# Two-layer fp32 network: gated FFNs, conv and attention mixers, memory cross-attention

A Trainium2 kernel in Tile, and a series of changes to it. Each change is traced through the code, then its result is given.

The fp32 operands of the projections and the attention scores are each split into a high and a low `F32R` part, and TensorE accumulates the partial products in PSUM tiles of the tags `acc` and `sc`; in the lines printed, `tr` tiles take transposes and column sums. `Stream` loads weight chunks into `raw` and splits them into `whi` and `wlo` on ScalarE and VectorE, ahead of the matmuls. `Order.run` fixes the order in which the code writes instructions: it keeps a modelled time `t`, calls fillers in deque order after adding their cost, and pops timed tasks once they are due. In the first `ffn`, from the end of `gates`, `pe.kept` and `ws.pin` pin many instructions with `tc.keep_in_program_order`, and the gate and up results wait in `w1` tiles (8 slots) until `spread` writes the norm scale and `known` releases the waiting evacuations. Tracked data dependencies and slot releases order the rest.

## The inputs

The reference program's inputs, by name, type and shape:

~~~text
x: float32 [1, 256, 1024]
mem: float32 [1, 256, 1024]
ffn1_norm: float32 [2, 1024]
ffn1_w_gate: float32 [2, 1024, 2816]
ffn1_w_up: float32 [2, 1024, 2816]
ffn1_w_down: float32 [2, 2816, 1024]
mix_norm: float32 [2, 1024]
ev_w_in: float32 [1, 1024, 2304]
ev_conv_w: float32 [1, 3, 512]
ev_sinks: float32 [1, 8]
ev_w_out: float32 [1, 1024, 1024]
od_w_in: float32 [1, 1024, 2048]
od_w_out: float32 [1, 1024, 1024]
rel_bias: float32 [32, 8]
xa_norm: float32 [2, 1024]
xa_w_q: float32 [2, 1024, 512]
xa_w_kv: float32 [2, 1024, 1024]
xa_w_o: float32 [2, 512, 1024]
mem_norm: float32 [1024]
ffn2_norm: float32 [2, 1024]
ffn2_w_gate: float32 [2, 1024, 2816]
ffn2_w_up: float32 [2, 1024, 2816]
ffn2_w_down: float32 [2, 2816, 1024]
final_norm: float32 [1024]
~~~

## The kernel

This version passes the check below. Parts that the changes do not touch are left out, as marked.

~~~python
import heapq
import math
from collections import deque
from contextlib import ExitStack
from itertools import chain
import numpy as np
import concourse.bacc as bacc
import concourse.bass as bass
import concourse.tile as tile
from concourse import mybir
from concourse.bass_utils import run_bass_kernel_spmd
from concourse.masks import make_identity
F32 = mybir.dt.float32
F32R = mybir.dt.float32r
AF = mybir.ActivationFunctionType
ALU = mybir.AluOpType
AX = mybir.AxisListType
PSUM = bass.MemoryType.PSUM
DRAM = bass.MemoryType.DRAM
P = 128
D = 1024
KT = D // P
S = 256
FF = 2816
FT = FF // P
DEPTH = 2
EPS = 1e-6
NEG = -1e30
BUCKETS = 32
MAX_DIST = 128
WINDOW = 128
WARM = 8
BLK = 8
CHUNK = 16
SIDE = 4
FIRST = KT * SIDE
STEP = S + SIDE * P
NTILES = 4 * (2 * KT * FT + FT * KT) + KT * 18 + KT * KT + KT * 16 + KT * KT + 2 * (KT * 12 + 4 * KT)
NORMS = ["ffn1_norm", "mix_norm", "xa_norm", "ffn2_norm"]
VCOL = {(n, l): (i * DEPTH + l) * KT for i, n in enumerate(NORMS) for l in range(DEPTH)}
# ... lines 41 to 43 left out
NVEC = VCOL["sinks"] + 8
class Stream:
    AHEAD_BLOCKS = 4
    AHEAD_CHUNKS = 3
    BUFS = 5
    def __init__(self, nc, pool, first, src):
        self.nc, self.pool, self.first, self.src = nc, pool, first, src
        self.order = []
        self.raw, self.split = {}, {}
        self.n_loaded = FIRST // BLK
        self.n_split = 0
        self.due = deque()
        self.n_due = 0
        self.fine = False
        self.part = None
        self.ahead = 2
        self.pin = None
    def _raw(self):
        return self.pool.tile([P, CHUNK * P], F32, name="raw", bufs=4)
    def load_first(self, x, xT):
        rows = []
        for k in range(KT):
            if k % 2 == 0:
                t = self.raw[k // 2] = self._raw()
            o = k % 2 * STEP
            if k % 2 == 0 and k > 0:
                self.nc.sync.dma_start(x[:, k:k + 2], xT[:, k:k + 2])
            cuts = (0, S + P, STEP) if k == 0 else (0, STEP) if k == 1 else (S, STEP)
            for i, j in zip(cuts, cuts[1:]):
                (self.nc.scalar if k == 1 else self.nc.sync).dma_start(t[:, o + i:o + j], self.first[k][:, i:j])
            rows.append(t[:, o:o + S] if k < 2 else x[:, k])
        self.nc.sync.dma_start(x[:, :2], xT[:, :2])
        return rows
    def chunk_of(self, b):
        if b * BLK < FIRST:
            return b, (S, STEP + S)
        c, o = divmod(b * BLK - FIRST, CHUNK)
        return FIRST // BLK + c, (o * P, (o + BLK // 2) * P)
    def _load_to(self, n):
        while self.n_loaded < min(n, FIRST // BLK + (NTILES - FIRST) // CHUNK):
            c = self.n_loaded
            t = self.raw[c] = self._raw()
            self.nc.sync.dma_start(t, self.src[c - FIRST // BLK])
            self.n_loaded += 1
    def _due_to(self, n):
        while self.n_due < min(n, NTILES // BLK):
            self.due.append(self.n_due)
            self.n_due += 1
    def begin(self):
# ... lines 93 to 95 left out
        hi = self.pool.tile([P, BLK * P], F32R, name="whi", bufs=self.BUFS)
        lo = self.pool.tile([P, BLK * P], F32R, name="wlo", bufs=self.BUFS)
        self.split[b] = (hi, lo)
        self.split.pop(b - self.BUFS, None)
        self.n_split = b + 1
        return hi, lo, self.raw[c], left, right
    def piece(self, block, i, j):
        hi, lo, raw, left, right = block
        o = left + i * P if i < BLK // 2 else right + (i - BLK // 2) * P
        src, at = raw[:, o:o + (j - i) * P], slice(i * P, j * P)
        for ins in (self.nc.scalar.activation(hi[:, at], src, AF.Copy),
                    self.nc.vector.tensor_tensor(lo[:, at], src, hi[:, at].bitcast(F32), op=ALU.subtract)):
            if self.pin:
                self.pin(ins)
    def step(self):
        if self.part:
            self.piece(self.part, BLK // 2, BLK)
            self.part = None
        elif self.due:
            self.part = self.begin()
            self.piece(self.part, 0, BLK // 2)
    def fill(self):
        if self.part:
            self.step()
        if not self.due:
            return
        block = self.begin()
        cuts = (0, BLK // 2, BLK) if self.fine else (0, BLK)
        for i, j in zip(cuts, cuts[1:]):
            self.piece(block, i, j)
    def flush(self):
        while self.due or self.part:
            self.fill()
    def take(self, name, layer, row, col, n=1, rows=1):
        i = len(self.order)
        for k in range(n):
            at = k % 2 * P
            self.order.append((name, layer, row, col + k * P, 1) if n == 1 else
                              (name, layer, row, col + 2 * at + k // 2, 2) if rows == 1 else
                              (name, layer, row + at, col + k // 2, 2))
        b, o = divmod(i, BLK)
        assert o + n <= BLK and n in (1, 4)
        self._load_to(self.chunk_of(b)[0] + 1 + self.AHEAD_CHUNKS)
        self._due_to(b + 1 + self.ahead)
        while self.n_split <= b:
            self.fill()
        if self.part and self.n_split == b + 1 and o + n > BLK // 2:
            self.step()
        hi, lo = self.split[b]
        return hi[:, o * P:(o + n) * P], lo[:, o * P:(o + n) * P]
class Order:
    def __init__(self):
        self.t = 0.0
        self.tasks = []
        self.n = 0
        self.kept = False
    def after(self, delay, fn, cost):
        heapq.heappush(self.tasks, (self.t + delay, self.n, fn, cost))
        self.n += 1
    def run(self, fillers):
        fillers = deque(fillers)
        while self.tasks or fillers:
            if self.tasks and self.tasks[0][0] <= self.t:
                self._task()
                continue
            ready = fillers[0][0]() if fillers else math.inf
            if ready <= self.t or (fillers and not self.tasks):
                _, fn, cost = fillers.popleft()
                self.t = max(self.t, ready if ready < math.inf else self.t)
                self.t += cost
                fn()
            elif self.tasks and self.tasks[0][0] <= ready:
                self.t = self.tasks[0][0]
                self._task()
            else:
                self.t = ready
    def _task(self):
        _, _, fn, cost = heapq.heappop(self.tasks)
        self.t += cost
        fn()
def always():
    return 0.0
def paired(t):
    return t.rearrange("p (b a) -> p a b", b=2)
def halves(t):
    return t.rearrange("p (b a) -> p b a", b=2)
def unpaired(ps):
    return ps.rearrange("p (a b) -> p b a", b=2)
class Split:
    def __init__(self, t):
        v = t.rearrange("p (b m a) -> p b m a", b=2, m=2)
        self.v, self.hi, self.lo = v, v[:, :, 0], v[:, :, 1]
        self.both = paired(t)
        self.high, self.low = self.both[:, :P], self.both[:, P:]
def build(nc, tc, ctx, a):
    consts = ctx.enter_context(tc.tile_pool(name="consts", bufs=1))
    wpool = ctx.enter_context(tc.tile_pool(name="wpool", bufs=1))
    act = ctx.enter_context(tc.tile_pool(name="act", bufs=1))
    psum = ctx.enter_context(tc.tile_pool(name="psum", bufs=1, space=PSUM))
    dram = ctx.enter_context(tc.tile_pool(name="dram", bufs=1, space=DRAM))
    def acc_tile():
        return psum.tile([P, 512], F32, name="acc", bufs=4)
    def sc_tile():
        return psum.tile([P, 512], F32, name="sc", bufs=2)
    def tr_tile():
        return psum.tile([P, 512], F32, name="tr", bufs=2)
    def w1():
        return act.tile([P, S], F32, name="w1", bufs=8)
    def w2():
        return act.tile([P, 512], F32, name="w2", bufs=6)
    def p2():
        return act.tile([P, 512], F32R, name="p2", bufs=4)
    x = consts.tile([P, KT, S], F32, name="x")
    vecs = consts.tile([P, NVEC], F32, name="vecs")
    warm = consts.tile([P, P], F32, name="warm")
# ... lines 211 to 215 left out
    ident = consts.tile([P, P], F32, name="ident")
    make_identity(nc, ident)
    ones = consts.tile([P, 1], F32, name="ones")
    nc.gpsimd.memset(ones, 1.0)
    mhalf = consts.tile([P, 2], F32, name="mhalf")
    nc.gpsimd.memset(mhalf, -0.5)
    nc.scalar.activation(act.tile([P, 2], F32, name="ms", bufs=2), warm[:, :2], AF.Silu)
# ... lines 223 to 226 left out
    def col(key, k):
        c = VCOL[key] + k
        return vecs[:, c:c + 1]
    class Normed:
        pass
    def new_normed(key, name, n_bufs, keep=False):
        n = Normed()
        n.key = key
        n.x = [None] * KT
        n.name, n.n_bufs = name, n_bufs
        n.acc = None
        n.ready = False
        n.waiting = []
        n.keep = keep
        return n
    def normed_tile(n, k, src, stream=None):
        g = col(n.key, k)
        n.x[k] = x2 = Split(act.tile([P, 2 * S], F32R, name=n.name, bufs=n.n_bufs))
        nc.scalar.activation(x2.hi, halves(src), AF.Copy, scale=g)
        nc.vector.scalar_tensor_tensor(x2.lo, halves(src), g, x2.hi.bitcast(F32), op0=ALU.mult, op1=ALU.subtract)
        if stream is not None:
            squares(n, k, stream)
    def keep(ins):
        return tc.keep_in_program_order(ins) if pe.kept else ins
    def squares(n, k, stream, pairs=KT - 2):
        if k < pairs:
            if k % 2 == 0:
                return
            sq = w2()
            keep(nc.scalar.activation(sq, stream[:, k - 1:k + 1].rearrange("p k s -> p (k s)"), AF.Square))
            if k == 1:
                n.acc = sq
            else:
                keep(nc.vector.tensor_tensor(n.acc, n.acc, sq, op=ALU.add))
            if k == pairs - 1:
                two, n.acc = n.acc, act.tile([P, S], F32, name="sqacc", bufs=2)
                keep(nc.vector.tensor_tensor(n.acc, two[:, :S], two[:, S:], op=ALU.add))
        else:
            sq = act.tile([P, S], F32, name="sq", bufs=1)
            nc.scalar.activation(sq, stream[:, k], AF.Square)
            nc.vector.tensor_tensor(n.acc, n.acc, sq, op=ALU.add)
    def norm_scale(n, delay=2300, unpin=False, wide=True, turn=True):
        def sums():
            pt = tr_tile()
            ms = act.tile([P, 2], F32, name="ms", bufs=2)
            for t in range(2):
                part = n.acc[:, t * P:(t + 1) * P]
                if turn:
                    nc.tensor.transpose(pt[:, t * P:(t + 1) * P], part, ident)
                else:
                    keep(nc.tensor.matmul(pt[:, t:t + 1], part, ones, start=True, stop=True))
            if turn:
                nc.vector.tensor_reduce(ms, halves(pt[:, :S]), axis=AX.X, op=ALU.add)
            keep(nc.vector.tensor_scalar(ms, ms if turn else pt[:, :2], 1.0 / D, EPS, op0=ALU.mult, op1=ALU.add))
            n.rcol = act.tile([P, 2], F32, name="rcolm" if n.keep else "rcol", bufs=1 if n.keep else 2)
            nc.gpsimd.tensor_tensor(n.rcol, ms, mhalf, op=ALU.pow)
            pe.after(*((2900 if pe.kept else 2200, spread, 120) if wide else (1400, known, 0)))
        def spread():
            pt = tr_tile()
            for t in range(2):
                keep(nc.tensor.transpose(pt[:, t * P:(t + 1) * P], n.rcol[:, t:t + 1].to_broadcast([P, P]), ident))
            n.rbc = act.tile([P, S], F32, name="rbcm" if n.keep else "rbc", bufs=1 if n.keep else 2)
            keep(nc.scalar.activation(n.rbc, pt[:, :S], AF.Copy))
            known()
        def known():
            n.ready = True
            ws.fine = False
            if unpin and not pe.kept:
                ws.pin = None
            n.pending = len(n.waiting)
            for i, fn in enumerate(n.waiting):
                pe.after(i * 2000, fn, 0) if pe.kept else fn()
            n.waiting = []
        pe.after(delay, sums, 250)
    def when_scaled(n, fn):
        if n.ready:
            fn()
        else:
            n.waiting.append(fn)
    def mm(ps, w, x2, start, stop):
        keep(nc.tensor.matmul(ps, w[0], x2.both, start=start, stop=False))
        keep(nc.tensor.matmul(ps[:, :S], w[1], x2.high, start=False, stop=stop))
    def mm_narrow(ps, w, x2, start, stop):
        nc.tensor.matmul(ps[:, :S], w[0], x2.high, start=start, stop=False)
        nc.tensor.matmul(ps[:, :S], w[0], x2.low, start=False, stop=False)
        nc.tensor.matmul(ps[:, :S], w[1], x2.high, start=False, stop=stop)
    def join(out, ps):
        keep(nc.scalar.activation(halves(out), unpaired(ps[:, S:]), AF.Copy))
        keep(nc.vector.tensor_tensor(halves(out), unpaired(ps[:, :S]), halves(out), op=ALU.add))
        return out
    def group(name, layer, c, n, evac, scaled=True):
        cell = []
        def part(ks):
            def go():
                if ks[0] == 0:
                    cell.append(acc_tile())
                ps = cell[0]
                for k in ks:
                    mm_narrow(ps, ws.take(name, layer, k * P, c), n.x[k], k == 0, k == KT - 1)
                if ks[-1] == KT - 1:
                    src = unpaired(ps[:, :S])
                    if not scaled:
                        evac(src)
                        return
                    if not n.ready:
                        src = halves(w1())
                        nc.scalar.activation(src, unpaired(ps[:, :S]), AF.Copy)
                    when_scaled(n, lambda: evac(src))
            return always, go, len(ks) * 327
        return [part(range(4)), part(range(4, 8))]
    def group_tok(name, layer, c, n, evac):
        ps = []
        def part(ks):
            def go():
                if ks[0] == 0:
                    ps.extend(acc_tile() for _ in range(2))
                for k in ks:
                    wh, wl = (paired(w) for w in ws.take(name, layer, k * P, c, 4))
                    for t in range(2):
                        xh, xl = (n.x[k].v[:, t, h] for h in range(2))
                        nc.tensor.matmul(ps[t], xh, wh, start=k == 0, stop=False)
                        nc.tensor.matmul(ps[t], xh, wl, start=False, stop=False)
                        nc.tensor.matmul(ps[t], xl, wh, start=False, stop=k == KT - 1)
                if ks[-1] == KT - 1:
                    when_scaled(n, lambda: evac(ps))
            return always, go, len(ks) * 1300
        return [part(range(k, k + 2)) for k in range(0, KT, 2)]
    def add_to_x(j, part, nxt):
        nc.vector.tensor_tensor(halves(x[:, j]), part, halves(x[:, j]), op=ALU.add)
        normed_tile(nxt, j, x[:, j], x)
    def split_into(x2, src):
        nc.scalar.activation(x2.hi, src, AF.Copy)
        nc.vector.tensor_tensor(x2.lo, src, x2.hi.bitcast(F32), op=ALU.subtract)
        return x2
    def h_tile():
        return Split(act.tile([P, 2 * S], F32R, name="h", bufs=FT))
    def split_tile(src):
        return split_into(h_tile(), src)
    def split_all(parts):
        for hi, _, src in parts:
            nc.scalar.activation(hi, src, AF.Copy)
        for hi, lo, src in parts:
            nc.vector.tensor_tensor(lo, src, hi.bitcast(F32), op=ALU.subtract)
    def to_tokens(out):
        tok = dram.tile([S, D], F32, name="tok")
        to = tok.rearrange("(c i) (k p j) -> p k i c j", i=32, p=4, j=32)
        for k in range(0, KT, 2):
            t = act.tile([P, 2 * S], F32, name="q2", bufs=2)
            tc.keep_in_program_order(nc.vector.transpose(t, x[:, k:k + 2].rearrange("p k s -> p (k s)")))
            for p in range(4):
                for i in range(2):
                    tc.keep_in_program_order(nc.gpsimd.dma_start(
                        to[p, k + i], t[32 * p:32 * p + 32, i * S:(i + 1) * S].rearrange("i (c j) -> i c j", j=32)))
        nc.gpsimd.dma_start(out, tok.rearrange("(u q) f -> q u f", u=2))
    def ffn(which, layer, n, nxt, first=False, last=False):
        h = [None] * FT
        cur = {}
        def gates():
            for f in range(SIDE):
                cur[f, 0] = (acc_tile if f < SIDE // 2 else sc_tile)()
            for k in range(KT):
                for f in range(SIDE):
                    w = ws.take(f"{which}_w_gate", layer, k * P, f * P)
                    mm(cur[f, 0], w, n.x[k], k == 0, k == KT - 1)
            pe.kept, ws.pin = True, tc.keep_in_program_order
            ws.fill()
            for k in range(4):
                squares(n, k, x, KT)
            ws.fill()
            for f in range(SIDE):
                cur[f, 0] = join(w1(), cur[f, 0])
            ws._due_to(FIRST // BLK + 3)
            ws.fill()
            for k in range(4, KT):
                squares(n, k, x, KT)
        def gate_up(f, part, ks):
            def go():
                if ks[0] == 0:
                    cur[f, part] = acc_tile()
                ps = cur[f, part]
                w = f"{which}_w_{'up' if part else 'gate'}"
                for k in ks:
                    mm(ps, ws.take(w, layer, k * P, f * P), n.x[k], k == 0, k == KT - 1)
                if ks[-1] == KT - 1:
                    if pe.kept:
                        ws.flush()
                    cur[f, part] = join(w1(), ps)
                    if part == 1:
                        if n.ready and pe.kept:
                            n.pending += 1
                        when_scaled(n, lambda: evac(f, cur[f, 0], cur[f, 1]))
                    if not n.ready:
                        ws.flush()
            return always, go, len(ks) * 327
        def evac(f, g, u):
            if pe.kept:
                evac_steps(f, g, u)
                return
            nc.vector.tensor_tensor(g, g, n.rbc, op=ALU.mult)
            nc.scalar.activation(g, g, AF.Silu)
            ws.fill()
            nc.vector.tensor_tensor(u, g, u, op=ALU.mult)
            ws.fill()
            h[f] = split_tile(halves(u))
            ws.flush()
        def evac_steps(f, g, u):
            def gate():
                keep(nc.vector.tensor_tensor(g, g, n.rbc, op=ALU.mult))
                keep(nc.scalar.activation(g, g, AF.Silu))
                pe.after(1300, high, 0)
            def high():
                keep(nc.vector.tensor_tensor(u, g, u, op=ALU.mult))
                h[f] = h_tile()
                keep(nc.scalar.activation(h[f].hi, halves(u), AF.Copy))
                pe.after(1300, low, 0)
            def low():
                keep(nc.vector.tensor_tensor(h[f].lo, halves(u), h[f].hi.bitcast(F32), op=ALU.subtract))
                n.pending -= 1
                if not n.pending:
                    pe.kept, ws.pin, ws.ahead = False, None, ws.AHEAD_BLOCKS
            gate()
        def down(j):
            def go():
                ps = acc_tile()
                ws.fine = j == KT - 1
                for k in range(FT):
                    w = ws.take(f"{which}_w_down", layer, k * P, j * P)
                    (mm_narrow if ws.fine else mm)(ps, w, h[k], k == 0, k == FT - 1)
                t = w1()
                part = unpaired(ps[:, :S]) if ws.fine else halves(join(t, ps))
                nc.vector.scalar_tensor_tensor(halves(t), part, 0.5, halves(n.rbc), op0=ALU.mult, op1=ALU.mult)
                add_to_x(j, halves(t), nxt)
                ws.flush()
            return always, go, FT * 327
        def down_tok():
            late = 2 * (ws.BUFS - 1)
            half_r = act.tile([P, 2], F32, name="half_r", bufs=1)
            pe.after(30000, lambda: nc.vector.tensor_scalar(half_r, n.rcol, 0.5, None, op0=ALU.mult), 0)
            pss, got, mean = {}, {}, [EPS, EPS]
            def part(fs, *regions):
                c = regions[0][1] // 512
                def go():
                    for f in fs:
                        if (f, c) not in got:
                            got[f, c] = ws.take(f"{which}_w_down", layer, f * P, c * 512, 4)
                        for reg in regions:
                            u, c0, c1 = reg
                            if f == 0:
                                pss[reg] = (sc_tile if c == 1 and c1 - c0 == 512 else acc_tile)()[:, :c1 - c0]
                            ps = pss[reg]
                            wh, wl = (paired(w)[:, (c0 - c * 512) // 2:(c1 - c * 512) // 2] for w in got[f, c])
                            hh, hl = (h[f].v[:, u, m] for m in range(2))
                            nc.tensor.matmul(ps, hh, wh, start=f == 0, stop=False)
                            nc.tensor.matmul(ps, hh, wl, start=False, stop=False)
                            nc.tensor.matmul(ps, hl, wh, start=False, stop=f == FT - 1)
                    if fs[-1] == FT - 1:
                        for u, c0, c1 in regions:
                            evac_tok(u, slice(c0, c1), pss[u, c0, c1])
                return always, go, sum(len(fs) * (c1 - c0) * 654 // 512 for _, c0, c1 in regions)
            def evac_tok(u, at, ps):
                y = xtok[:, u, at]
                nc.vector.scalar_tensor_tensor(y, ps, half_r[:, u:u + 1], y, op0=ALU.mult, op1=ALU.add)
                ms = act.tile([P, 1], F32, name="mean", bufs=4)
                junk = w2()[:, :at.stop - at.start]
                nc.vector.tensor_tensor_reduce(junk, y, y, 1.0 / D, mean[u], ALU.mult, ALU.add, ms)
                mean[u] = ms
                if at.stop < D:
                    nc.gpsimd.tensor_tensor(y, y, gfin[:, at], op=ALU.mult)
                    return
                r = act.tile([P, 1], F32, name="rcol", bufs=2)
                nc.gpsimd.tensor_tensor(r, ms, mhalf[:, 0:1], op=ALU.pow)
                nc.vector.tensor_tensor(y, y, gfin[:, at], op=ALU.mult)
                out = a["out"][u * P:(u + 1) * P]
                cuts = (0, 384, 704, D)
                nc.scalar.activation(xtok[:, u, :cuts[1]], xtok[:, u, :cuts[1]], AF.Copy, scale=r)
                nc.scalar.dma_start(out[:, :cuts[1]], xtok[:, u, :cuts[1]])
                for i, j in zip(cuts[1:], cuts[2:]):
                    nc.vector.tensor_scalar(xtok[:, u, i:j], xtok[:, u, i:j], r, None, op0=ALU.mult)
                    nc.sync.dma_start(out[:, i:j], xtok[:, u, i:j])
            end = range(FT - late, FT)
            right = ((0, 512, D), (1, 512, 768), (1, 768, D))
            return [part(range(i, i + 2), (0, 0, 512), (1, 0, 512)) for i in range(0, FT, 2)] + [
                part(range(FT - late), *right)] + [part(end, reg) for reg in right]
        norm_scale(n, 16500 if first else 2300, unpin=True, turn=not first)
        parts = (range(4), range(4, KT))
        ups = [(always, gates, FIRST * 327)] if first else []
        ups += [gate_up(f, part, ks) for f in range(FT) for part in range(2) for ks in parts
                if not (first and part == 0 and f < SIDE)]
        if last:
            xtok = act.tile([P, 2, D], F32, name="bias", bufs=1)
            gfin = act.tile([P, D], F32, name="kT", bufs=1)
            src = a["final_norm"]
            nc.sync.dma_start(gfin, bass.AP(tensor=src.tensor, offset=src.offset, ap=[[0, P], [1, D]]))
            when_scaled(n, lambda: pe.after(6000, lambda: to_tokens(xtok), 0))
        pe.run(ups + (down_tok() if last else [down(j) for j in range(KT)]))
    def small(name):
        return act.tile([P, 2], F32, name=name, bufs=4)
    def normalize(pr, spans, den):
        inv = small("inv")
        nc.vector.reciprocal(inv, den)
        for t, (a0, a1) in enumerate(spans):
            nc.scalar.activation(pr[:, a0:a1], pr[:, a0:a1], AF.Copy, scale=inv[:, t:t + 1])
    CAUSAL = ((0, P), (P, 3 * P))
    FULL = ((0, S), (S, 2 * S))
    def softmax(pss, bias, sink):
        pr = w2()
        neg, den = small("neg"), small("den")
        for t, (a0, a1) in enumerate(CAUSAL):
            view = halves if len(pss[t].shape) == 3 else lambda v: v
            b = bias[:, :] if t else bias[:, P:]
            nc.vector.tensor_tensor_reduce(view(pr[:, a0:a1]), pss[t], view(b), -1.0,
# ... lines 538 to 550 left out
    def q2_tile():
        return Split(act.tile([P, 2 * S], F32R, name="q2", bufs=2))
# ... lines 553 to 650 left out
    def attend_causal(q, k2, bias, prs):
        def go_scores():
            q2 = split_into(q2_tile(), halves(q))
            ps = sc_tile()
            for t, (out, kh, kl) in enumerate(((ps[:, :P], k2.hi[:, 0], k2.lo[:, 0]), (ps[:, P:3 * P], k2.high, k2.low))):
                qh, ql = (q2.v[:, t, m] for m in range(2))
                nc.tensor.matmul(out, qh, kh, start=True, stop=False)
                nc.tensor.matmul(out, qh, kl, start=False, stop=False)
                nc.tensor.matmul(out, ql, kh, start=False, stop=True)
            prs.append(softmax([ps[:, :P], unpaired(ps[:, P:3 * P])], bias, None))
        pe.after(1400, go_scores, 680)
    def attend_two(q, k2, v2, biases, sinks, done):
        state = {}
        def go_scores():
            q2 = split_into(q2_tile(), halves(q))
            both = [sc_tile(), sc_tile()]
            for t in range(2):
                ps = both[t][:, :(t + 1) * S]
                kh, kl = (paired(k)[:, :(t + 1) * P] for k in k2)
                qh, ql = (q2.v[:, t, m] for m in range(2))
                nc.tensor.matmul(ps, qh, kh, start=True, stop=False)
                nc.tensor.matmul(ps, qh, kl, start=False, stop=False)
                nc.tensor.matmul(ps, ql, kh, start=False, stop=True)
            state["p"] = [softmax([ps[:, :(t + 1) * S].rearrange("p (k s) -> p s k", s=2)[:, s] for t, ps in enumerate(both)],
                                  biases[s], sinks[s]) for s in range(2)]
            weigh_two(state["p"], v2, store, 5600)
        def store(out):
            x2 = h_tile()
            parts = [(slice(64 * s, 64 * s + 64), out[64 * s:64 * s + 64, s]) for s in range(2)]
            split_all([(x2.hi[r], x2.lo[r], halves(src)) for r, src in parts])
            done(x2)
        pe.after(1400, go_scores, 1000)
    def out_proj(name, layer, o, nxt, early, side=4):
        n_k = len(o)
        fillers = []
        for js, cuts in ((range(0, side), (0, *early, n_k)), (range(side, KT), (0, n_k))):
            ps = {}
            for part, j in [(range(*cut), j) for cut in zip(cuts, cuts[1:]) for j in js]:
                def ready(part=part):
                    got = [o[k] for k in part]
                    return math.inf if any(g is None for g in got) else max(g[1] for g in got)
                def go(j=j, part=part, ps=ps):
                    if part[0] == 0:
                        ps[j] = sc_tile() if 4 <= j < side else acc_tile()
                    for k in part:
                        mm_narrow(ps[j], ws.take(name, layer, k * P, j * P), o[k][0], k == 0, k == n_k - 1)
                    if part[-1] == n_k - 1:
                        add_to_x(j, unpaired(ps[j][:, :S]), nxt)
                        ws.flush()
                fillers.append((ready, go, len(part) * 327))
        return fillers
    line = dram.tile([2, 8, 384], F32, name="line")
    dists = dram.tile([2, P, 8, 384], F32, name="dists")
    def make_bias(behind):
        t = act.tile([8, 768 + BUCKETS + 1], F32, name="kT", bufs=1)
        by, tab = t[:, :768], t[:, 768:]
        nc.gpsimd.tensor_copy(tab[:, :1], behind[:8, :1])
        nc.gpsimd.dma_start(tab, a["table"])
        w, near = 384, S - BUCKETS // 2
        for col, i, j in runs():
            if i < near:
                nc.gpsimd.tensor_copy(by[:, w + i:w + j], tab[:, col:col + 1].to_broadcast([8, j - i]))
        nc.gpsimd.tensor_copy(by[:, w + near:w + S], tab[:, BUCKETS // 2:BUCKETS])
        for i, j in ((0, S - WINDOW), (w + S, w + 384)):
            nc.gpsimd.tensor_copy(by[:, i:j], tab[:, BUCKETS:].to_broadcast([8, j - i]))
        nc.gpsimd.tensor_copy(by[:, S - WINDOW:w], by[:, w + S - WINDOW:])
        nc.gpsimd.dma_start(line.rearrange("w h i -> h w i"), by.rearrange("h (w i) -> h w i", w=2))
        for i in range(2):
            nc.gpsimd.dma_start(dists[i], bass.AP(tensor=line.tensor, offset=line.offset + i * 8 * 384,
                                                  ap=[[0, P], [1, 8 * 384]]).rearrange("p (h i) -> p h i", h=8))
    def load_bias(which):
        t = act.tile([P, 8, 256], F32, name="bias", bufs=1)
        nc.gpsimd.dma_start(t, bass.AP(tensor=dists.tensor, offset=dists.offset + which * P * 8 * 384 + 127,
                                       ap=[[8 * 384 - 1, P], [384, 8], [1, 256]]))
        return t
    made = {}
    def k_groups(name, layer, c, n, k2):
        def evac(h):
            def fn(t):
                k = w1()
                nc.vector.tensor_tensor(halves(k), t, halves(n.rbc), op=ALU.mult)
                split_into(k2[h], halves(k))
            return fn
        return [f for h in range(4) for f in group(name, layer, c + h * P, n, evac(h))]
    def v_group(name, layer, c, n, vh, vl):
        def evac(pss):
            for t, ps in enumerate(pss):
                r = n.rcol[:, t:t + 1]
                nc.scalar.activation(vh[:, t], ps, AF.Copy, scale=r)
                nc.vector.scalar_tensor_tensor(vl[:, t], ps, r, vh[:, t].bitcast(F32), op0=ALU.mult, op1=ALU.subtract)
        return group_tok(name, layer, c, n, evac)
    def mem_v_group(layer, half, vh, vl):
        at = slice(half * S, (half + 1) * S)
        ps = []
        def evac(t):
            r = mn.rcol[:, t:t + 1]
            nc.scalar.activation(vh[:, t, at], ps[t], AF.Copy, scale=r)
            nc.vector.scalar_tensor_tensor(vl[:, t, at], ps[t], r, vh[:, t, at].bitcast(F32), op0=ALU.mult, op1=ALU.subtract)
        def part(k0):
            def go():
                if k0 == 0:
                    ps.extend(acc_tile()[:, :S] for _ in range(2))
                w = [[paired(w) for w in ws.take("xa_w_kv", layer, k * P, 512 + half * S, 4, 2)] for k in (k0, k0 + 2)]
                for t in range(2):
                    for k in range(k0, k0 + 4):
                        xh, xl = (mn.x[k].v[:, t, m] for m in range(2))
                        wh, wl = (w[:, k % 2 * P:(k % 2 + 1) * P] for w in w[(k - k0) // 2])
                        nc.tensor.matmul(ps[t], xh, wh, start=k == 0, stop=False)
                        nc.tensor.matmul(ps[t], xh, wl, start=False, stop=False)
                        nc.tensor.matmul(ps[t], xl, wh, start=False, stop=k == KT - 1)
                    if k0 + 4 == KT:
                        evac(t)
                if k0 + 4 == KT:
                    made[layer, half] = pe.t + 1300
            return always, go, 8 * 3 * 112
        return [part(0), part(4)]
    def collector(o, i):
        def done(t):
            o[i] = (t, pe.t + 900)
        return done
    def kv2_tiles():
        k = act.tile([P, 4 * S], F32R, name="kT", bufs=1)
        for s in range(4):
            r = slice(64 * (1 - s % 2), 64 * (1 - s % 2) + 64)
            nc.gpsimd.memset(k[r, s * S:(s + 1) * S].bitcast(F32), 0.0)
        v = act.tile([P, 2 * S], F32R, name="v", bufs=1)
        return (k[:, :2 * S], k[:, 2 * S:]), (v[:, :S], v[:, S:])
    def even_mixer(n, nxt, bias, sinks, kv2, extra):
# ... lines 779 to 790 left out
            def go():
                pt = tr_tile()
                for i in range(2):
                    nc.tensor.transpose(pt[:, i * P:(i + 1) * P], vT[:, i * P:(i + 1) * P], ident)
                nc.scalar.activation(v2[0], pt[:, :S], AF.Copy)
                nc.vector.tensor_tensor(v2[1], pt[:, :S], v2[0].bitcast(F32), op=ALU.subtract)
            pe.after(800, go, 150)
        def evac_q(i):
            def fn(t):
                q = w1()
                nc.vector.scalar_tensor_tensor(halves(q), t, 64 ** -0.5, halves(n.rbc), op0=ALU.mult, op1=ALU.mult)
                attend_two(q, k2, lambda t: [v[:, t * P:(t + 1) * P] for v in v2], [bias[:, i], bias[:, i + 4]],
                           [[t[:, h:h + 1] for t in sinks] for h in (i, i + 4)], collector(o, 4 + i))
            return fn
        conv = {}
        def evac_c(c):
            def fn(t):
                conv[c] = act.tile([P, S], F32, name="cg", bufs=1)
                nc.scalar.activation(halves(conv[c]), t, AF.Copy)
            return fn
        def square_scale():
            n.rsq = act.tile([P, S], F32, name="sq", bufs=1)
            nc.scalar.activation(n.rsq, n.rbc, AF.Square)
        def evac_u(c):
            def fn(t):
                u = w1()
                nc.vector.tensor_tensor(halves(u), t, halves(n.rsq), op=ALU.mult)
                cv = act.tile([P, S + 2], F32, name="cv", bufs=2)
                nc.gpsimd.memset(cv[:, :2], 0.0)
                nc.gpsimd.tensor_tensor(cv[:, 2:], u, conv[c], op=ALU.mult)
                conv[c] = cv
            return fn
        def evac_b(c):
            def fn(t):
                cv = conv[c]
                taps = [col("conv", j * 4 + c) for j in range(3)]
                b = w1()
                nc.vector.tensor_tensor(halves(b), t, halves(n.rbc), op=ALU.mult)
                y = w1()
                nc.scalar.activation(y, cv[:, :S], AF.Copy, scale=taps[0])
                nc.vector.scalar_tensor_tensor(y, cv[:, 1:S + 1], taps[1], y, op0=ALU.mult, op1=ALU.add)
                nc.vector.scalar_tensor_tensor(y, cv[:, 2:S + 2], taps[2], y, op0=ALU.mult, op1=ALU.add)
                nc.vector.tensor_tensor(y, y, b, op=ALU.mult)
                collector(o, c)(split_tile(halves(y)))
                ws.flush()
            return fn
        W = "ev_w_in"
# ... lines 838 to 846 left out
    def odd_mixer(n, nxt, bias, extra):
        k2 = [h_tile() for _ in range(4)]
        vh, vl = (act.tile([P, 2, 512], F32R, name=name, bufs=1) for name in ("kT", "v"))
        o = [None] * 8
        prs = [[] for _ in range(4)]
        def evac_q(h):
            c, s = divmod(h, 2)
            def store(out):
                tiles = [h_tile() for _ in range(2)]
                split_all([(t.hi, t.lo, halves(out[:, i])) for i, t in enumerate(tiles)])
                for i, t in enumerate(tiles):
                    collector(o, 2 * c + i)(t)
            def fn(t):
                q = w1()
                nc.vector.scalar_tensor_tensor(halves(q), t, 128 ** -0.5, halves(n.rbc), op0=ALU.mult, op1=ALU.mult)
                attend_causal(q, k2[c], bias[:, h], prs[c])
                if s == 1:
                    weigh_two(prs[c], lambda t: [v[:, t, c * P:(c + 1) * P] for v in (vh, vl)], store, 6600)
            return fn
        W = "od_w_in"
        f = k_groups(W, 0, 1024, n, k2) + v_group(W, 0, 1536, n, vh, vl)
        for h in range(8):
            f += group(W, 0, h * P, n, evac_q(h))
        norm_scale(n)
        pe.run(f + extra + out_proj("od_w_out", 0, o, nxt, (6,)))
    def memory(layer, n, nxt, k2):
        o = [None] * 4
        v2 = act.tile([P, 2, 2, 512], F32R, name="bias", bufs=1)
        def scale():
            n.rs = small("rs")
            nc.vector.tensor_scalar(n.rs, n.rcol, 128 ** -0.5, None, op0=ALU.mult)
        def evac_q(h):
            def fn(t):
                at = slice(h * P, (h + 1) * P)
                attend_all(n, split_into(q2_tile(), t), k2[h], lambda u: (v2[:, 0, u, at], v2[:, 1, u, at]),
                           lambda: made.get((layer, h // 2), math.inf), collector(o, h))
                ws.step()
            return fn
        when_scaled(n, scale)
        norm_scale(n, wide=False)
        ws.pin = tc.keep_in_program_order
        f = [group("xa_w_q", layer, h * P, n, evac_q(h), scaled=False) for h in range(4)]
        v = [mem_v_group(layer, i, v2[:, 0], v2[:, 1]) for i in range(2)]
        pe.run(f[0] + f[1] + v[0] + f[2] + f[3] + v[1] + out_proj("xa_w_o", layer, o, nxt, (2, 3), side=6))
    xn = lambda key: new_normed(key, "x", KT)
    n = xn(("ffn1_norm", 0))
    ws._due_to(ws.AHEAD_BLOCKS)
    for k in range(KT):
        normed_tile(n, k, first_rows[k])
        if k % 2 == 0:
            block = ws.begin()
        cuts = (0, 1, SIDE) if k == 0 else (0, SIDE)
        for i, j in zip(cuts, cuts[1:]):
            ws.piece(block, k % 2 * SIDE + i, k % 2 * SIDE + j)
    ws._load_to(ws.n_loaded + 1)
    nxt = xn(("mix_norm", 0))
    early = {}
    nsinks = consts.tile([P, 8], F32, name="nsinks")
    def biases():
        nc.vector.tensor_scalar(nsinks, vecs[:, VCOL["sinks"]:VCOL["sinks"] + 8], -1.0, None, op0=ALU.mult)
        make_bias(n.rbc)
        early["bias"] = load_bias(0)
    mn = new_normed("mem_norm", "h", FT, keep=True)
    def load_mem():
        mem = wpool.tile([P, KT, S], F32, name="raw", bufs=4)
        nc.sync.dma_start(mem, a["memT"])
        return mem
    def mem_scale():
        mem = load_mem()
        for k in range(KT):
            squares(mn, k, mem)
        norm_scale(mn, 30000)
    pe.after(30000, biases, 0)
    pe.after(60000, mem_scale, 0)
    ffn("ffn1", 0, n, nxt, first=True)
    bias, sinks = early["bias"], (vecs[:, VCOL["sinks"]:VCOL["sinks"] + 8], nsinks)
    def mem_keys(layer):
        k2 = act.tile([P, 4, 2 * S], F32R, name="k2", bufs=1)
        keys[layer] = [Split(k2[:, h]) for h in range(4)]
        pe.after(9000, lambda: [normed_tile(mn, k, m[:, k]) for m in [load_mem()] for k in range(KT)], 0)
        return k_groups("xa_w_kv", layer, 0, mn, keys[layer])
    keys = {}
# ... lines 929 to 953 left out
def tokens_last(m):
    return np.ascontiguousarray(m.reshape(S, KT, P).transpose(2, 1, 0))
def kernel(**inputs):
# ... lines 957 to 960 left out
    a = {k: nc.dram_tensor(f"in_{k}", s, F32, kind="ExternalInput").ap() for k, s in shapes.items()}
    a["out"] = nc.dram_tensor("out", (S, D), F32, kind="ExternalOutput").ap()
# ... lines 963 to 999 left out
~~~

## The check

Each version is built for the chip and then run in the instruction-level simulator with its race detector on. The run must end, and the outputs must be finite and agree with the reference within bounds. A version can fail by a data race (a PSUM bank conflict among them), a semaphore race, a deadlock, NaN or inf, wrong values, a read of memory that it has not written, or a refusal by the build. The simulator fills memory that was never written with NaN and refuses most reads of bytes that still belong to an earlier tile. Tile gives a tile its slot at its first write; tiles of one tag take their slots in the order in which the code first writes them, while other ready work may be reordered; a deadlock over slots is found when the kernel is built.

## Change 1, to the kernel above

~~~diff
--- before.py
+++ after.py
@@ -412,8 +412,6 @@
                         ws.flush()
                     cur[f, part] = join(w1(), ps)
                     if part == 1:
-                        if n.ready and pe.kept:
-                            n.pending += 1
                         when_scaled(n, lambda: evac(f, cur[f, 0], cur[f, 1]))
                     if not n.ready:
                         ws.flush()
@@ -680,10 +678,10 @@
             split_all([(x2.hi[r], x2.lo[r], halves(src)) for r, src in parts])
             done(x2)
         pe.after(1400, go_scores, 1000)
-    def out_proj(name, layer, o, nxt, early, side=4):
+    def out_proj(name, layer, o, nxt, early):
         n_k = len(o)
         fillers = []
-        for js, cuts in ((range(0, side), (0, *early, n_k)), (range(side, KT), (0, n_k))):
+        for js, cuts in ((range(0, 4), (0, *early, n_k)), (range(4, 8), (0, n_k))):
             ps = {}
             for part, j in [(range(*cut), j) for cut in zip(cuts, cuts[1:]) for j in js]:
                 def ready(part=part):
@@ -691,7 +689,7 @@
                     return math.inf if any(g is None for g in got) else max(g[1] for g in got)
                 def go(j=j, part=part, ps=ps):
                     if part[0] == 0:
-                        ps[j] = sc_tile() if 4 <= j < side else acc_tile()
+                        ps[j] = acc_tile()
                     for k in part:
                         mm_narrow(ps[j], ws.take(name, layer, k * P, j * P), o[k][0], k == 0, k == n_k - 1)
                     if part[-1] == n_k - 1:
@@ -887,7 +885,7 @@
         ws.pin = tc.keep_in_program_order
         f = [group("xa_w_q", layer, h * P, n, evac_q(h), scaled=False) for h in range(4)]
         v = [mem_v_group(layer, i, v2[:, 0], v2[:, 1]) for i in range(2)]
-        pe.run(f[0] + f[1] + v[0] + f[2] + f[3] + v[1] + out_proj("xa_w_o", layer, o, nxt, (2, 3), side=6))
+        pe.run(f[0] + f[1] + v[0] + f[2] + f[3] + v[1] + out_proj("xa_w_o", layer, o, nxt, (2, 3)))
     xn = lambda key: new_normed(key, "x", KT)
     n = xn(("ffn1_norm", 0))
     ws._due_to(ws.AHEAD_BLOCKS)
~~~

The change drops the `n.pending` increment for `up` groups that finish while `n.ready` and `pe.kept` hold, and gives `out_proj` two fixed groups of four outputs, all in `acc_tile()`. Two things are to be checked: whether `pe.kept` and `ws.pin` are cleared at a point that suits every `evac_steps` still under way, and whether the four `acc` slots suffice while `out_proj` holds partial sums open.

`sums` runs at 17254 and `known` at 21298 with four waiting groups, so `n.pending` is 4 and their `gate` steps fall due 2000 apart. `high` of f = 0 issues at 22606, before the ninth `join(w1(), ps)` at 23914, so that `join` has a free slot. The `up` of f = 4 enters `evac_steps` uncounted at 26530. `low` runs for f = 0, 1, 4 and 2; the fourth, at 29146, clears `pe.kept` and `ws.pin` while `low` of f = 3 is still due. That one issues unpinned at 30454 and takes the count to -1, which `if not n.pending` ignores. Its operands `u` and `h[f].hi` have earlier writers, and tracked dependencies order it.

`out_proj` opens j = 0 to 3 in four `acc` tiles, the same four that `side=6` put there. Fillers leave the deque in order, so the next fillers are parts of these four j until each reaches `stop`; timed tasks that come between meet the same four open tiles as with `side=6`. `add_to_x` then reads `ps[j]`, and j = 4 to 7 ask for tiles after those reads. Four slots suffice.

Verdict: it passes the check.

Result: the version passed the check.

## Change 2, on top of change 1

~~~diff
--- before.py
+++ after.py
@@ -412,6 +412,8 @@
                         ws.flush()
                     cur[f, part] = join(w1(), ps)
                     if part == 1:
+                        if n.ready and pe.kept:
+                            n.pending += 1
                         when_scaled(n, lambda: evac(f, cur[f, 0], cur[f, 1]))
                     if not n.ready:
                         ws.flush()
@@ -505,7 +507,7 @@
             right = ((0, 512, D), (1, 512, 768), (1, 768, D))
             return [part(range(i, i + 2), (0, 0, 512), (1, 0, 512)) for i in range(0, FT, 2)] + [
                 part(range(FT - late), *right)] + [part(end, reg) for reg in right]
-        norm_scale(n, 16500 if first else 2300, unpin=True, turn=not first)
+        norm_scale(n, 17300 if first else 2300, unpin=True, turn=not first)
         parts = (range(4), range(4, KT))
         ups = [(always, gates, FIRST * 327)] if first else []
         ups += [gate_up(f, part, ks) for f in range(FT) for part in range(2) for ks in parts
~~~

The change restores the `n.pending` increment for late `up` groups and raises the first `norm_scale` delay from 16500 to 17300. Two things are to be checked: whether each `w1` slot that a pinned `join` needs is released by instructions placed before that `join`, and whether `n.pending` reaches zero only after `low` has run for every `f` handled by `evac_steps`.

`gates` ends at 10464 with four `join`s, and each half of `gate_up` costs 1308. The `up` parts of f = 0 to 3 add four `join`s, the last at 21178, so all eight `w1` slots are held. `sums` runs at 18562, which makes `spread` due at 21462. f = 4's first half ends at 22486; `spread` and `gate` of f = 0 run at 22606, and `high` is due at 23906. The second half of f = 4 moves time to 23914 and is called before due tasks are popped, so the ninth `join` is written before `high`.

A slot frees only after `high` reads `g` or `low` reads `u`. Both are pinned on VectorE behind the `join`'s addition, which reads the `join`'s activation. The activation waits for a slot, the slot for `high`, `high` for the addition, the addition for the activation.

`n.pending` starts at 4, gains one before each later `evac` under `pe.kept` and loses one per `low`, so that count is right. The `w1` circle remains.

Verdict: it deadlocks.

Result: the version deadlocked.

~~~text
DeadlockException: Deadlock detected!
Tile cv_2844 (needed by I-2845, InstMemset from kernel.py::819) is waiting for a slot of tag 'cv' (without tag= or offset=, a tile's tag is its name) of pool 'act' (bufs=2); all of that tag's slots are held by cv_2626, cv_2738.
Tile raw_545 (needed by I-546, InstDMACopy from kernel.py::86) is waiting for a slot of tag 'raw' (without tag= or offset=, a tile's tag is its name) of pool 'wpool' (bufs=4); all of that tag's slots are held by raw_276, raw_322, raw_379, raw_447.
Tile w1_408 (needed by I-409, InstActivation from kernel.py::314) is waiting for a slot of tag 'w1' (without tag= or offset=, a tile's tag is its name) of pool 'act' (bufs=8); all of that tag's slots are held by w1_251, w1_254, w1_257, w1_260, w1_294, w1_318, w1_344, w1_375.
[cut]
~~~

## Change 3, on top of change 1

~~~diff
--- before.py
+++ after.py
@@ -295,7 +295,7 @@
                 ws.pin = None
             n.pending = len(n.waiting)
             for i, fn in enumerate(n.waiting):
-                pe.after(i * 2000, fn, 0) if pe.kept else fn()
+                pe.after(i * 2620, fn, 0) if pe.kept else fn()
             n.waiting = []
         pe.after(delay, sums, 250)
     def when_scaled(n, fn):
@@ -412,6 +412,8 @@
                         ws.flush()
                     cur[f, part] = join(w1(), ps)
                     if part == 1:
+                        if n.ready and pe.kept:
+                            n.pending += 1
                         when_scaled(n, lambda: evac(f, cur[f, 0], cur[f, 1]))
                     if not n.ready:
                         ws.flush()
@@ -505,7 +507,7 @@
             right = ((0, 512, D), (1, 512, 768), (1, 768, D))
             return [part(range(i, i + 2), (0, 0, 512), (1, 0, 512)) for i in range(0, FT, 2)] + [
                 part(range(FT - late), *right)] + [part(end, reg) for reg in right]
-        norm_scale(n, 16500 if first else 2300, unpin=True, turn=not first)
+        norm_scale(n, 17300 if first else 2300, unpin=True, turn=not first)
         parts = (range(4), range(4, KT))
         ups = [(always, gates, FIRST * 327)] if first else []
         ups += [gate_up(f, part, ks) for f in range(FT) for part in range(2) for ks in parts
~~~

The change spaces the waiting evacuations 2620 apart instead of 2000, restores the `n.pending` increment, and raises the first `norm_scale` delay to 17300. Two things are to be checked: whether every pinned `join` takes a `w1` slot whose last reader is issued before it, and whether `n.pending` reaches zero only after the last `low` of the groups in `evac_steps`.

`known` queues waiting entry i at `i * 2620`, so entry 0 still starts at once and only entries 1 to 3 move. The time of `known` follows from the delay: `up` of f = 2 ends at 18312, `sums` runs at 18562, and `spread` is due at 21462. Eight `join`s, four in `gates` and four for `up` of f = 0 to 3, hold all eight `w1` slots from 21178. f = 4's first half ends at 22486, `spread` and `gate` of f = 0 run at 22606, and `high` is due at 23906. `run` adds a filler's cost and calls it before looking at tasks, so the second half, at 23914, issues the ninth `join` first.

Its activation needs a `w1` slot. The earliest release is `high`'s product, the last read of `g`. That product is pinned behind the `join`'s addition, which reads the activation's result. Activation waits on slot, slot on product, product on addition, addition on activation.

`n.pending`, 4 plus one per `up` that ends later under `pe.kept` and minus one per `low`, matches the groups still in `evac_steps`, yet no schedule exists.

Verdict: it deadlocks.

Result: the version deadlocked.

~~~text
DeadlockException: Deadlock detected!
Tile cv_2844 (needed by I-2845, InstMemset from kernel.py::819) is waiting for a slot of tag 'cv' (without tag= or offset=, a tile's tag is its name) of pool 'act' (bufs=2); all of that tag's slots are held by cv_2626, cv_2738.
Tile raw_541 (needed by I-542, InstDMACopy from kernel.py::86) is waiting for a slot of tag 'raw' (without tag= or offset=, a tile's tag is its name) of pool 'wpool' (bufs=4); all of that tag's slots are held by raw_276, raw_322, raw_379, raw_444.
Tile w1_408 (needed by I-409, InstActivation from kernel.py::314) is waiting for a slot of tag 'w1' (without tag= or offset=, a tile's tag is its name) of pool 'act' (bufs=8); all of that tag's slots are held by w1_251, w1_254, w1_257, w1_260, w1_294, w1_318, w1_344, w1_375.
[cut]
~~~

## Change 4, on top of change 1

~~~diff
--- before.py
+++ after.py
@@ -66,13 +66,10 @@
             if k % 2 == 0:
                 t = self.raw[k // 2] = self._raw()
             o = k % 2 * STEP
-            if k % 2 == 0 and k > 0:
-                self.nc.sync.dma_start(x[:, k:k + 2], xT[:, k:k + 2])
-            cuts = (0, S + P, STEP) if k == 0 else (0, STEP) if k == 1 else (S, STEP)
+            cuts = (0, S + P, STEP) if k == 0 else (0, STEP)
             for i, j in zip(cuts, cuts[1:]):
                 (self.nc.scalar if k == 1 else self.nc.sync).dma_start(t[:, o + i:o + j], self.first[k][:, i:j])
-            rows.append(t[:, o:o + S] if k < 2 else x[:, k])
-        self.nc.sync.dma_start(x[:, :2], xT[:, :2])
+            rows.append(t[:, o:o + S])
         return rows
     def chunk_of(self, b):
         if b * BLK < FIRST:
@@ -136,7 +133,7 @@
         b, o = divmod(i, BLK)
         assert o + n <= BLK and n in (1, 4)
         self._load_to(self.chunk_of(b)[0] + 1 + self.AHEAD_CHUNKS)
-        self._due_to(b + 1 + self.ahead)
+        self._due_to(b + 1 + self.AHEAD_BLOCKS)
         while self.n_split <= b:
             self.fill()
         if self.part and self.n_split == b + 1 and o + n > BLK // 2:
@@ -291,11 +288,12 @@
         def known():
             n.ready = True
             ws.fine = False
-            if unpin and not pe.kept:
+            if unpin:
                 ws.pin = None
-            n.pending = len(n.waiting)
-            for i, fn in enumerate(n.waiting):
-                pe.after(i * 2000, fn, 0) if pe.kept else fn()
+            if pe.kept:
+                pe.kept, ws.ahead = False, ws.AHEAD_BLOCKS
+            for fn in n.waiting:
+                fn()
             n.waiting = []
         pe.after(delay, sums, 250)
     def when_scaled(n, fn):
@@ -395,7 +393,6 @@
             ws.fill()
             for f in range(SIDE):
                 cur[f, 0] = join(w1(), cur[f, 0])
-            ws._due_to(FIRST // BLK + 3)
             ws.fill()
             for k in range(4, KT):
                 squares(n, k, x, KT)
@@ -417,9 +414,6 @@
                         ws.flush()
             return always, go, len(ks) * 327
         def evac(f, g, u):
-            if pe.kept:
-                evac_steps(f, g, u)
-                return
             nc.vector.tensor_tensor(g, g, n.rbc, op=ALU.mult)
             nc.scalar.activation(g, g, AF.Silu)
             ws.fill()
@@ -427,22 +421,6 @@
             ws.fill()
             h[f] = split_tile(halves(u))
             ws.flush()
-        def evac_steps(f, g, u):
-            def gate():
-                keep(nc.vector.tensor_tensor(g, g, n.rbc, op=ALU.mult))
-                keep(nc.scalar.activation(g, g, AF.Silu))
-                pe.after(1300, high, 0)
-            def high():
-                keep(nc.vector.tensor_tensor(u, g, u, op=ALU.mult))
-                h[f] = h_tile()
-                keep(nc.scalar.activation(h[f].hi, halves(u), AF.Copy))
-                pe.after(1300, low, 0)
-            def low():
-                keep(nc.vector.tensor_tensor(h[f].lo, halves(u), h[f].hi.bitcast(F32), op=ALU.subtract))
-                n.pending -= 1
-                if not n.pending:
-                    pe.kept, ws.pin, ws.ahead = False, None, ws.AHEAD_BLOCKS
-            gate()
         def down(j):
             def go():
                 ps = acc_tile()
@@ -505,7 +483,7 @@
             right = ((0, 512, D), (1, 512, 768), (1, 768, D))
             return [part(range(i, i + 2), (0, 0, 512), (1, 0, 512)) for i in range(0, FT, 2)] + [
                 part(range(FT - late), *right)] + [part(end, reg) for reg in right]
-        norm_scale(n, 16500 if first else 2300, unpin=True, turn=not first)
+        norm_scale(n, 17300 if first else 2300, unpin=True, turn=not first)
         parts = (range(4), range(4, KT))
         ups = [(always, gates, FIRST * 327)] if first else []
         ups += [gate_up(f, part, ks) for f in range(FT) for part in range(2) for ks in parts
~~~

The change takes all first rows from `raw`, drops the `xT` copies in `load_first`, removes `evac_steps`, lets `known` end pinned mode, uses `AHEAD_BLOCKS` throughout and delays the first `norm_scale`. Two things are to be checked: whether `x` is fully written before `squares` and `add_to_x` read it, and whether every pinned `join` finds a `w1` slot released by earlier instructions.

In the version it starts from, `load_first` fills `x` with four copies: `x[:, k:k + 2]` for k = 2, 4 and 6, and `x[:, :2]`. The diff deletes all four. The rows now land in `raw` only, and `rows` holds `raw` slices, so `normed_tile` works without `x`. `gates` still calls `squares(n, k, x, KT)`. At k = 0 it returns; at k = 1 it issues the `AF.Square` activation on rows 0 and 1 of `x`. `add_to_x` first writes `x[:, j]` later, in `down`, and takes the same row as an operand. The square therefore reads bytes that the deleted copies used to write, and nothing printed writes them before it.

Eight `join`s hold the eight `w1` slots by 21178. `spread` runs at 22606, where `known` clears `pe.kept` and calls all four `evac`s, the last readers of those tiles. The ninth `join` comes at 23914, after them. The slots are in order, so the build gets past this place and the run meets the unwritten `x`.

Verdict: it reads memory that it has not written, or goes out of bounds.

Result: the version read memory that it had not written, or went out of bounds.

~~~text
RuntimeError: Attempt to read data for sbuf tensor x_69 (id: 6) accessed memory that's uninitialized
~~~

## Change 5, on top of change 1

~~~diff
--- before.py
+++ after.py
@@ -291,11 +291,12 @@
         def known():
             n.ready = True
             ws.fine = False
-            if unpin and not pe.kept:
+            if unpin:
                 ws.pin = None
-            n.pending = len(n.waiting)
-            for i, fn in enumerate(n.waiting):
-                pe.after(i * 2000, fn, 0) if pe.kept else fn()
+            if pe.kept:
+                pe.kept, ws.ahead = False, ws.AHEAD_BLOCKS
+            for fn in n.waiting:
+                fn()
             n.waiting = []
         pe.after(delay, sums, 250)
     def when_scaled(n, fn):
@@ -395,7 +396,6 @@
             ws.fill()
             for f in range(SIDE):
                 cur[f, 0] = join(w1(), cur[f, 0])
-            ws._due_to(FIRST // BLK + 3)
             ws.fill()
             for k in range(4, KT):
                 squares(n, k, x, KT)
@@ -417,9 +417,6 @@
                         ws.flush()
             return always, go, len(ks) * 327
         def evac(f, g, u):
-            if pe.kept:
-                evac_steps(f, g, u)
-                return
             nc.vector.tensor_tensor(g, g, n.rbc, op=ALU.mult)
             nc.scalar.activation(g, g, AF.Silu)
             ws.fill()
@@ -427,22 +424,6 @@
             ws.fill()
             h[f] = split_tile(halves(u))
             ws.flush()
-        def evac_steps(f, g, u):
-            def gate():
-                keep(nc.vector.tensor_tensor(g, g, n.rbc, op=ALU.mult))
-                keep(nc.scalar.activation(g, g, AF.Silu))
-                pe.after(1300, high, 0)
-            def high():
-                keep(nc.vector.tensor_tensor(u, g, u, op=ALU.mult))
-                h[f] = h_tile()
-                keep(nc.scalar.activation(h[f].hi, halves(u), AF.Copy))
-                pe.after(1300, low, 0)
-            def low():
-                keep(nc.vector.tensor_tensor(h[f].lo, halves(u), h[f].hi.bitcast(F32), op=ALU.subtract))
-                n.pending -= 1
-                if not n.pending:
-                    pe.kept, ws.pin, ws.ahead = False, None, ws.AHEAD_BLOCKS
-            gate()
         def down(j):
             def go():
                 ps = acc_tile()
@@ -505,7 +486,10 @@
             right = ((0, 512, D), (1, 512, 768), (1, 768, D))
             return [part(range(i, i + 2), (0, 0, 512), (1, 0, 512)) for i in range(0, FT, 2)] + [
                 part(range(FT - late), *right)] + [part(end, reg) for reg in right]
-        norm_scale(n, 16500 if first else 2300, unpin=True, turn=not first)
+        if first:
+            for k in range(KT):
+                pe.after(12000 + 1800 * (k // 2), lambda k=k: squares(n, k, x), 0)
+        norm_scale(n, 18900 if first else 2300, unpin=True, turn=not first)
         parts = (range(4), range(4, KT))
         ups = [(always, gates, FIRST * 327)] if first else []
         ups += [gate_up(f, part, ks) for f in range(FT) for part in range(2) for ks in parts
@@ -896,6 +880,9 @@
         cuts = (0, 1, SIDE) if k == 0 else (0, SIDE)
         for i, j in zip(cuts, cuts[1:]):
             ws.piece(block, k % 2 * SIDE + i, k % 2 * SIDE + j)
+        if k == KT // 2 - 1:
+            nc.gpsimd.tensor_copy(x[:, 0, :1], block[1][:, :1].bitcast(F32))
+            nc.sync.dma_start(x, a["xT"])
     ws._load_to(ws.n_loaded + 1)
     nxt = xn(("mix_norm", 0))
     early = {}
~~~

The change removes `evac_steps`, ends pinned mode in `known`, schedules `squares` as timed tasks, delays the first `norm_scale` to 18900 and adds a whole-`x` load. Two things are to be checked: whether `n.acc` holds each row's square exactly once when `sums` reads it, and whether each `w1` slot that a pinned `join` needs can be released without instructions pinned after that `join`.

`gates` still sums all eight rows into `n.acc`. The timed tasks then start over: at k = 1 `n.acc = sq` replaces the sum, k = 3 and 5 add pairs, the fold follows at `k == pairs - 1`, and k = 6 and 7 add single rows. The last two are due at 17400 and run at 18312; `sums` runs at 19870. Each row counts once.

Four `join`s in `gates` and four for `up` of f = 0 to 3, the last at 21178, fill the eight `w1` slots. `sums` makes `spread` due at 22770. f = 4's first half ends at 22486, so its second half goes next and at 23794 issues a ninth `join`, with `pe.kept` still true.

The held tiles' last readers are the `evac` calls in `known`, and their first product reads `n.rbc`. `spread` writes `n.rbc` with a ScalarE activation pinned after the `join`'s own. The `join` waits for a slot, the slot for `evac`, `evac` for `n.rbc`, and `n.rbc` for the `join`.

Verdict: it deadlocks.

Result: the version deadlocked.

~~~text
DeadlockException: Deadlock detected!
Tile cv_2862 (needed by I-2863, InstMemset from kernel.py::801) is waiting for a slot of tag 'cv' (without tag= or offset=, a tile's tag is its name) of pool 'act' (bufs=2); all of that tag's slots are held by cv_2644, cv_2756.
Tile w1_419 (needed by I-420, InstActivation from kernel.py::315) is waiting for a slot of tag 'w1' (without tag= or offset=, a tile's tag is its name) of pool 'act' (bufs=8); all of that tag's slots are held by w1_253, w1_256, w1_259, w1_262, w1_296, w1_325, w1_356, w1_393.
Tile acc_574 (needed by I-577, InstMatmult from kernel.py::308) is waiting for a slot of tag 'acc' (without tag= or offset=, a tile's tag is its name) of pool 'psum' (bufs=4); all of that tag's slots are held by acc_396, acc_451, acc_489, acc_511.
[cut]
~~~
